# A change to a kernel

A Trainium2 kernel in Tile. Each change is traced through the code before it is run; then its result is given, and at the end why.

## The inputs

From the reference program:

~~~python
D_MODEL = 2048
BATCH = 1
SEQ = 512
DEPTH = 1
N_META = 16
CHUNK = 128
PAD = CHUNK - N_META
A_HEADS = 8
A_DK = 64
A_DV = 2 * A_DK
Q_W = A_HEADS * 2 * A_DK
V_W = A_HEADS * A_DV
D_SSM = D_MODEL
S_HEADDIM = 64
S_HEADS = D_SSM // S_HEADDIM
S_GROUPS = 4
S_HPG = S_HEADS // S_GROUPS
S_STATE = 128
S_CONV = 4
CONV_DIM = D_SSM + 2 * S_GROUPS * S_STATE
SPLIT_SIZES = [Q_W, Q_W, V_W, V_W, D_SSM, CONV_DIM, S_HEADS, D_MODEL, D_MODEL]
P_IN = sum(SPLIT_SIZES)
SPLIT_IDX = [int(v) for v in np.cumsum(SPLIT_SIZES)[:-1]]
EPS = 1e-6
NEG = -1e30
kernel_name = 'hybrid_diffattn_ssd_gated_merge'
_first_inputs = setup_inputs
_narrow_inputs = setup_inputs
~~~

The reference program's inputs, by name, type and shape:

~~~text
x: float32 [1, 512, 2048]
meta: float32 [16, 2048]
norm_g: float32 [1, 2048]
w_in: float32 [1, 2048, 13344]
conv_w: float32 [1, 4, 3072]
conv_b: float32 [1, 3072]
dt_bias: float32 [1, 32]
a_log: float32 [1, 32]
d_skip: float32 [1, 32]
ssm_norm_g: float32 [1, 2048]
lam_q1: float32 [1, 64]
lam_k1: float32 [1, 64]
lam_q2: float32 [1, 64]
lam_k2: float32 [1, 64]
subln_g: float32 [1, 128]
w_br_attn: float32 [1, 1024, 2048]
w_br_ssm: float32 [1, 2048, 2048]
w_out: float32 [1, 2048, 2048]
final_g: float32 [2048]
~~~

## The kernel

This version passes the check below. Parts that the changes do not touch are left out, as marked.

~~~python
from contextlib import ExitStack
import numpy as np
import concourse.bass as bass
import concourse.tile as tile
from concourse import mybir
from concourse._compat import with_exitstack
from concourse.masks import make_identity
F32 = mybir.dt.float32
F32R = mybir.dt.float32r
AF = mybir.ActivationFunctionType
ALU = mybir.AluOpType
PSUM = bass.MemoryType.PSUM
DRAM = bass.MemoryType.DRAM
P = 128
D = 2048
S = 512
M = 16
L = S + M
HL = L // 2
KT = D // P
NT = S // P
EPS = 1e-6
NH = 8
NG = 4
HPG = 8
LAM_INIT = 0.2
FAR = 1e33
MA_FIRST = 4
C_Q, C_K, C_V, C_G, C_Z, C_X = 0, 1024, 2048, 3072, 4096, 6144
C_B, C_C, C_DT, C_MA, C_MS = 8192, 8704, 9216, 9248, 11296
ORDER = ("P1", "P5", "P6", "P7", "P4", "P2", "P3")
K_IN = (list(range(8)), list(range(8, 16)))
K_ATT = ([0, 2, 4, 6], [1, 3, 5, 7])
K_SSM = ([4 * g + j for g in range(NG) for j in range(2)], [4 * g + 2 + j for g in range(NG) for j in range(2)])
def plan():
    def gate(name, i):
        return (name, i, "S", "in", [({"ma": C_MA, "ms": C_MS, "z": C_Z}[name] + 256 * i, 256)])
    jobs = [("ma", 0, "F", "in", [(C_MA, 256)]), ("dt", 0, "F", "dt", [(0, P)])]
    for h in range(NH):
        jobs.append(("qk", h, "S", "in", [(C_Q + P * h, P), (C_K + P * h, P)]))
        jobs.append(("vg", h, "S", "in", [(C_V + P * h, P), (C_G + P * h, P)]))
    jobs += [gate("ma", i) for i in range(1, MA_FIRST)]
    for g in range(NG):
        jobs.append(("bc", g, "S", "in", [(C_B + P * g, P), (C_C + P * g, P)]))
    for j in range(8):
        jobs.append(("xs", j, "S", "in", [(C_X + 256 * j, 256)]))
    rest = [("ma", i) for i in range(MA_FIRST, 8)] + [("ms", i) for i in range(8)]
    for g in range(NG):
        jobs += [gate("z", 2 * g), gate("z", 2 * g + 1)]
        for _ in range((2, 2, 2, 6)[g]):
            jobs.append(gate(*rest.pop(0)))
    for i in range(8):
        jobs.append(("ya", i, "F", "att", [(256 * i, 256)]))
    for i in range(8):
        jobs.append(("ys", i, "S", "ssm", [(256 * i, 256)]))
    for i in range(4):
        jobs.append(("out", i, "T", "out", [(512 * i, 512)]))
    return jobs
def halves(mat):
    return {"in": K_IN, "att": K_ATT, "ssm": K_SSM}[mat]
def pack_weights(mats):
    out = []
    for _, _, form, mat, cols in plan():
        w = mats[mat]
        w = np.concatenate([w[:, c:c + n] for c, n in cols], axis=1)
        w = w.reshape(-1, P, w.shape[1])
        if form == "S":
            k0, k1 = halves(mat)
            blocks = [w[k0, :, :P], w[k0, :, P:], w[k1, :, P:], w[k1, :, :P]]
            w = np.concatenate([b.transpose(1, 0, 2).reshape(P, -1) for b in blocks], axis=1)
            out.append(w.reshape(P, -1, 1024).transpose(1, 0, 2))
        else:
            kt = 1024 // w.shape[2]
            out.append(w.reshape(-1, kt, P, w.shape[2]).transpose(0, 2, 1, 3).reshape(-1, P, 1024))
    return np.ascontiguousarray(np.concatenate(out, axis=0))
@with_exitstack
def block_kernel(ctx, tc, t_in, out):
    nc = tc.nc
    act, dve, pool, pe, sp = nc.scalar, nc.vector, nc.gpsimd, nc.tensor, nc.sync
    wd = t_in["w_all"]
    jobs = plan()
    const = ctx.enter_context(tc.tile_pool(name="const", bufs=1))
    wp = ctx.enter_context(tc.tile_pool(name="wp", bufs=1))
    xb = ctx.enter_context(tc.tile_pool(name="xb", bufs=1))
    dram = ctx.enter_context(tc.tile_pool(name="dram", bufs=1, space=DRAM))
    pss = ctx.enter_context(tc.tile_pool(name="pss", bufs=1, space=PSUM))
    def side_ps():
        return pss.tile([P, 512], F32, tag="s", bufs=4, name="s_ps")
    def dense_ps():
        return psd.tile([P, 512], F32, tag="d", bufs=ps_bufs, name="d_ps")
    d_ths = dram.tile([KT, P, S], F32, name="d_ths")
    d_tha = dram.tile([KT, P, S], F32, name="d_tha")
    d_t1 = dram.tile([KT, P, S], F32, name="d_t1")
    d_yg = dram.tile([2, 2, P, 8, 256], F32, name="d_yg")
    d_oa = dram.tile([2, 2, P, 4, 256], F32, name="d_oa")
    d_acs = dram.tile([32, S], F32, name="d_acs")
    d_dt = dram.tile([32, L], F32, name="d_dt")
    d_x = dram.tile([24, P, L], F32, name="d_x")
    d_sz = dram.tile([KT, P, S], F32, name="d_sz")
    tiles_of = []
    n_tiles = 0
    for _, _, form, mat, _ in jobs:
        n = 2 if mat in ("att", "dt") else 8 if form == "T" else 4
        tiles_of.append(list(range(n_tiles, n_tiles + n)))
        n_tiles += n
    WB = 5
    wt = {}
    wstate = {"next": 0, "done": 0}
    def pump(most=1 << 30):
        while wstate["next"] < min(wstate["done"] + WB, n_tiles, most):
            i = wstate["next"]
            w = wp.tile([P, 1024], F32, tag="w", bufs=WB, name="w")
            sp.dma_start(w, wd[i])
            wt[i] = w
            wstate["next"] += 1
    def release(n=1):
        wstate["done"] += n
        pump()
    def split(src, n=512):
        h = wp.tile([P, 512], F32R, tag="wh", bufs=5, name="wh")
        l = wp.tile([P, 512], F32R, tag="wl", bufs=5, name="wl")
        act.activation(h[:, :n], src, AF.Copy)
        dve.tensor_tensor(l[:, :n], src, h[:, :n].bitcast(F32), ALU.subtract)
        return h, l
    def padd(dst, a, b):
        pool.tensor_tensor(dst, a, b, ALU.add)
    def psub(dst, a, b):
        pool.tensor_tensor(dst, a, b, ALU.subtract)
    def vsub(dst, a, b):
        dve.tensor_tensor(dst, a, b, ALU.subtract)
    def vadd(dst, a, b):
        dve.tensor_tensor(dst, a, b, ALU.add)
    def pmul(dst, a, b):
        pool.tensor_tensor(dst, a, b, ALU.mult)
    tasks, active = [], []
    pace = {"space": 4, "since": 1 << 30, "max": 3, "steps": 1}
    def run_side():
        pace["since"] += 1
        if tasks and len(active) < pace["max"] and pace["since"] >= pace["space"]:
            active.append(tasks.pop(0))
            pace["since"] = 0
        for g in list(active):
            if next(g, 0) is not None:
                active.remove(g)
    def drain():
        while tasks or active:
            run_side()
    xv = {}
    TOK = {"P1": "B11", "P5": "T1", "P6": "T2", "P7": "T3", "P4": "T4", "P2": "B21", "P3": "B22"}
    def strassen(ji, width, lo, dst, fin, add=None):
        mat = jobs[ji][3]
        kp = 4 if mat == "att" else 8
        nu = kp // 4
        st = {}
        add = add or padd
        def block(b, u):
            at = {"A11": 0, "A21": 1, "A22": 2, "A12": 3}[b] * nu + u
            return wt[tiles_of[ji][at // 2]][:, (at % 2) * 512:(at % 2 + 1) * 512]
        def sums(p, u):
            us = slice(u * 512, (u + 1) * 512)
            pump()
            if p == "P5":
                if u == 0:
                    st["S"] = wp.tile([P, 1024], F32, tag="S", bufs=1, name="S")
                padd(st["S"][:, us], block("A21", u), block("A22", u))
            elif p == "P6":
                psub(st["S"][:, us], st["S"][:, us], block("A11", u))
            elif p == "P7":
                psub(block("A21", u), block("A11", u), block("A21", u))
            elif p == "P3":
                psub(block("A12", u), block("A12", u), st["S"][:, us])
        def prep(p, u):
            pump()
            if p in ("P5", "P6"):
                return split(st["S"][:, u * 512:(u + 1) * 512])
            r = split(block({"P1": "A11", "P7": "A21", "P4": "A22", "P2": "A12", "P3": "A12"}[p], u))
            if u == nu - 1:
                release({"P7": 2, "P4": 1, "P3": 1}.get(p, 0))
            return r
        def ctile(tag):
            st[tag] = wp.tile([P, HL], F32, tag=tag, bufs=1, name=tag)
            return st[tag][:, :width]
        def quadrant(f, n, eng, a, b):
            d = dst(f, n)
            skip = width - d.shape[-1]
            eng(d, a[:, skip:width], b[:, skip:width])
            later(lambda: fin(f, n, d))
        def post(p, ps):
# ... lines 189 to 196 left out
            elif p == "P7":
                vadd(ctile("u3"), a, st["u2"][:, :width])
                quadrant(1, 1, add, st["u3"], st["c5"])
            elif p == "P4":
                quadrant(1, 0, vadd, a, st["u3"])
            elif p == "P2":
                quadrant(0, 0, vadd, a, st["c1"])
            else:
                quadrant(0, 1, vadd, a, st["u4"])
        def mm(p, u, h, l):
            if u == 0:
                st["ps"] = dense_ps()
            ps = st["ps"]
            xh, xl = xv[TOK[p]]
            for k in range(4):
                kk = 4 * u + k
                ks = slice(k * P, (k + 1) * P)
                for i, (a, x) in enumerate(((h, xh), (h, xl), (l, xh))):
                    pe.matmul(ps[:, :width], lhsT=a[:, ks], rhs=x[:, kk, lo:lo + width],
                              start=(kk == 0 and i == 0), stop=(kk == kp - 1 and i == 2))
            if u == nu - 1:
                later(lambda: post(p, ps))
        for p in ORDER:
            for u in range(nu):
                yield (lambda p=p, u=u: sums(p, u)), (lambda p=p, u=u: prep(p, u)), (lambda hl, p=p, u=u: mm(p, u, *hl))
    def plain(ji, evac, lo=0, width=256, banks=None):
        form, mat = jobs[ji][2], jobs[ji][3]
        nc_ = len(tiles_of[ji])
        st = {}
        def prep(c, u):
            pump()
            r = split(wt[tiles_of[ji][c]][:, u * 512:(u + 1) * 512])
            if u == 1:
                release(1)
            return r
        def tok(kk):
            if mat in ("att", "out"):
                return ("B11", "B12") if kk % 2 == 0 else ("B21", "B22"), kk // 2
            return ("B11", "B12") if kk < 8 else ("B21", "B22"), kk % 8
        def mm(c, u, h, l):
            first, last = c == 0 and u == 0, c == nc_ - 1 and u == 1
            if form == "T":
                if first:
                    st["b"] = [dense_ps() for _ in range(NT)]
                q, ki = tok(2 * c + u)
                for t in range(NT):
                    xh, xl = xv[q[t // 2]]
                    ts = slice(lo + (t % 2) * P, lo + (t % 2 + 1) * P)
                    for i, (a, b) in enumerate(((xh, h), (xl, h), (xh, l))):
                        pe.matmul(st["b"][t], lhsT=a[:, ki, ts], rhs=b,
                                  start=(first and i == 0), stop=(last and i == 2))
                    if last:
                        evac(t, st["b"][t])
                return
            nf = 1 if mat == "dt" else 2
            kt = 4 // nf
            if first:
                st["b"] = banks() if banks else [dense_ps() for _ in range(2 * nf)]
            for f in range(nf):
                for n in range(2):
                    b = st["b"][2 * f + n]
                    for k in range(kt):
                        q, ki = tok(2 * kt * c + kt * u + k)
                        xh, xl = xv[q[n]]
                        cs = slice(k * nf * P + f * P, k * nf * P + (f + 1) * P)
                        for i, (a, x) in enumerate(((h, xh), (h, xl), (l, xh))):
                            pe.matmul(b[:, :width], lhsT=a[:, cs], rhs=x[:, ki, lo:lo + width],
                                      start=(first and k == 0 and i == 0), stop=(last and k == kt - 1 and i == 2))
                    if last:
                        evac(f, n, b[:, :width])
        for c in range(nc_):
            for u in range(2):
                yield None, (lambda c=c, u=u: prep(c, u)), (lambda hl, c=c, u=u: mm(c, u, *hl))
    SUMS, LOOK = 2, 3
    summed, waiting, posts = [], [], []
    def later(fn, units=1):
        posts.append([units, fn])
    def run_posts():
        due, rest = [], []
        for e in posts:
            e[0] -= 1
            (rest if e[0] >= 0 else due).append(e)
        posts[:] = rest
        for _, fn in due:
            fn()
    def run_unit():
        hl, mm, beside, after = waiting.pop(0)
        mm(hl)
        run_posts()
        if after is not None:
            later(after, 6)
        if beside:
            for _ in range(pace["steps"]):
                run_side()
    def prepare():
        prep, *rest = summed.pop(0)
        waiting.append((prep(), *rest))
        if len(waiting) > LOOK:
            run_unit()
    def dense(units, beside=True, after=None, before=None):
        units = list(units)
        for i, (sums, prep, mm) in enumerate(units):
            if len(summed) >= SUMS:
                prepare()
            if before and i in before:
                before[i]()
            if sums:
                sums()
            summed.append((prep, mm, beside, after if i == len(units) - 1 else None))
    def flush_units():
        while summed:
            prepare()
        while waiting:
            run_unit()
    def flush():
        flush_units()
        while posts:
            run_posts()
    job_at = {(j[0], j[1]): ji for ji, j in enumerate(jobs)}
    def cload(name, shape, pl=None):
        t = (pl or const).tile(shape, F32, name=f"c_{name}")
        sp.dma_start(t, t_in[name])
        return t
    def xslot(pl, tag, shape):
        n = shape[0] * shape[1]
        t = pl.tile([P, 8 * (256 if pl is yp else HL)], F32R, tag=tag, bufs={"x": 8, "y": 6}[tag], name=tag)
        return t[:, :n].rearrange("p (k n) -> p k n", k=shape[0])
    def xsplit(dst, src, ks):
        h, l = dst
        act.activation(h[:, ks], src, AF.Copy)
        dve.tensor_tensor(l[:, ks], src, h[:, ks].bitcast(F32), ALU.subtract)
    gn = cload("norm_g", [P, KT])
    actx = ExitStack()
    yp = None
    ps_bufs = 3
    psd = actx.enter_context(tc.tile_pool(name="psd", bufs=1, space=PSUM))
    pso = actx.enter_context(tc.tile_pool(name="pso", bufs=1, space=PSUM))
    xt = actx.enter_context(tc.tile_pool(name="xt", bufs=1))
    gq = actx.enter_context(tc.tile_pool(name="gq", bufs=2))
    stx = ExitStack()
    st0 = stx.enter_context(tc.tile_pool(name="st0", bufs=1))
    for v in ("B11", "T1", "B22", "B21"):
        xv[v] = tuple(xslot(xb, "x", (8, HL)) for _ in range(2))
    for v in ("B12",):
        xv[v] = tuple(xslot(xt, "y", (8, HL)) for _ in range(2))
    quad = {}
    HK = (slice(0, 4), slice(4, 8))
    G = lambda v: gn[:, 0:8] if v[1] == "1" else gn[:, 8:16]
    def quad_load(pl, v, i, tag):
        q = pl.tile([P, 8, HL], F32, tag=tag, name=f"q_{v}")
        for ks in HK:
            sp.dma_start(q[:, ks], t_in["xT"][i, :, ks])
        return q
    for i, v in enumerate(("B11", "B12", "B22", "B21")):
        quad[v] = quad_load(st0, v, i, "q" + v)
        pump(i + 1)
    def gmul(eng, v, ks):
        q = quad[v][:, ks]
        g4 = G(v)[:, ks].unsqueeze(2).to_broadcast([P, 4, HL])
        if eng is act:
            for k in range(ks.start, ks.stop):
                act.activation(quad[v][:, k], quad[v][:, k], AF.Copy, scale=G(v)[:, k:k + 1])
        elif eng is pool:
            pmul(q, q, g4)
        else:
            dve.tensor_tensor(q, q, g4, ALU.mult)
    q11, q12, q22, q21 = (quad[v] for v in ("B11", "B12", "B22", "B21"))
    def raw(v, ks, eng):
        gmul(eng, v, ks)
        xsplit(xv[v], quad[v][:, ks], ks)
    def x_pair(va, vb, ks, ea, eb):
        raw(va, ks, ea)
        raw(vb, ks, eb)
    def x_t(v, d, p, m, eng):
        for ks in HK:
            eng.tensor_tensor(d[:, ks], p[:, ks], m[:, ks], ALU.subtract)
            xsplit(xv[v], d[:, ks], ks)
    ident = const.tile([P, P], F32, name="ident")
    make_identity(nc, ident)
    mhalf = const.tile([P, 8], F32, name="mhalf")
    pool.memset(mhalf, -0.5)
    rb = const.tile([P, 2, HL], F32, name="rb")
    r5 = const.tile([P, NT + 1], F32, name="r5")
    rh5 = const.tile([P, NT + 1], F32, name="rh5")
    ss = const.tile([P, NT + 1, 2], F32, name="ss")
    s5 = const.tile([P, NT + 1], F32, name="s5")
    nlam = const.tile([P, 1], F32, name="nlam")
    ls = const.tile([P, 2], F32, name="ls")
    gat = cload("subln_g", [P, 1])
    def token_scale():
        dve.memset(ss, 0.0)
        for t in range(NT):
            xw = xslot(xt, "y", (1, D))[:, 0].bitcast(F32)
            sp.dma_start(xw, t_in["x"][t * P:(t + 1) * P])
            for i in range(2):
                act.activation(xw[:, 1024 * i:1024 * (i + 1)], xw[:, 1024 * i:1024 * (i + 1)], AF.Square,
                               accum_out=ss[:, t, i:i + 1])
        for i in range(2):
            xw = wp.tile([P, 1024], F32, tag="S", bufs=1, name="S")[:M]
            sp.dma_start(xw, t_in["meta"][:, 1024 * i:1024 * (i + 1)])
            act.activation(xw, xw, AF.Square, accum_out=ss[:M, NT, i:i + 1])
        dve.tensor_reduce(s5, ss, mybir.AxisListType.X, ALU.add)
        dve.tensor_scalar(s5, s5, 1.0 / D, EPS, ALU.mult, ALU.add)
        pool.tensor_tensor(r5, s5, mhalf[:, :NT + 1], ALU.pow)
        dve.tensor_scalar(rh5, r5, 0.5, None, ALU.mult)
        ps = side_ps()
        for t in range(NT):
# ... lines 404 to 406 left out
        ps = side_ps()
        pe.matmul(ps[:, :M], lhsT=r5[:M, NT:NT + 1].to_broadcast([M, P]), rhs=ident[:M, :M],
                  start=True, stop=True)
        act.activation(rb[:, :, :8], ps[:, :M].rearrange("p (n t) -> p n t", n=2), AF.Copy)
        lv = st0.tile([P, 4, 64], F32, name="lv")
        sp.dma_start(lv, t_in["lam"])
        for i in range(2):
            dve.tensor_tensor(lv[:, i, :], lv[:, 2 * i, :], lv[:, 2 * i + 1, :], ALU.mult)
        dve.tensor_reduce(ls, lv[:, 0:2, :], mybir.AxisListType.X, ALU.add)
        act.activation(ls, ls, AF.Exp)
        dve.scalar_tensor_tensor(nlam, ls[:, 1:2], -LAM_INIT, ls[:, 0:1], ALU.add, ALU.subtract)
        dve.tensor_scalar(gat, gat, 0.5 * (1.0 - LAM_INIT), None, ALU.mult)
    def rbr(n):
        return rb[:, n, 8:]
    def to_natural(dst, d, n):
        pmul(dst[:, 8 * n:8 * n + 8], d[:, :8], rb[:, n, :8])
        pmul(dst[:, M + 256 * n:M + 256 * (n + 1)], d[:, 8:], rb[:, n, 8:])
    def gate_job(name, idx, spill):
        th = {}
        def dst(f, n):
            if f not in th:
                th[f] = gq.tile([P, S], F32, tag="gth", bufs=2, name="gth")
            return th[f][:, 256 * n:256 * (n + 1)]
        def fin(f, n, d):
            def squash():
                act.activation(d, d, AF.Tanh, scale=0.5)
                act.activation(d, d, AF.Copy, bias=1.0)
                if (f, n) in ((1, 0), (0, 1)):
                    sp.dma_start(spill[2 * idx + f], th[f])
            pmul(d, d, rbr(n))
            later(squash, 3)
        return strassen(job_at[name, idx], 256, 8, dst, fin, vadd)
    def copy_out(f, n, b):
        if n == 0:
            gath[f] = gq.tile([P, S], F32, tag="gth", bufs=2, name="gth")
        d = gath[f][:, 256 * n:256 * (n + 1)]
        if f == 0:
            act.activation(d, b, AF.Copy)
        else:
            dve.tensor_copy(d, b)
        def squash():
            act.activation(d, d, AF.Tanh, scale=0.5)
            act.activation(d, d, AF.Copy, bias=1.0)
            if n == 1:
                sp.dma_start(d_tha[f], gath[f])
        later(lambda: pmul(d, d, rbr(n)), 12)
        later(squash, 15)
    gath = {}
    dense(plain(job_at["ma", 0], copy_out, 8, 256, lambda: [dense_ps() for _ in range(3)] + [side_ps()]), before={
        0: lambda: x_pair("B11", "B12", HK[0], dve, act), 1: lambda: x_pair("B11", "B12", HK[1], dve, act),
        2: lambda: x_pair("B21", "B22", HK[0], dve, act), 3: lambda: x_pair("B21", "B22", HK[1], dve, act),
        4: lambda: x_t("T1", q11, q12, q11, dve),
        5: token_scale})
    dtc = st0.tile([P, L], F32, tag="xh", name="xh")[:32]
    def dt_out(f, n, b):
        act.activation(dtc[:, HL * n:HL * (n + 1)], b[:32], AF.Copy)
        def scaled():
            d = dtc[:, HL * n:HL * (n + 1)]
            dve.tensor_tensor(d, d, rb[:32, n], ALU.mult)
            sp.dma_start(d_dt[:, 8 * n:8 * n + 8], d[:, :8])
            sp.dma_start(d_dt[:, M + 256 * n:M + 256 * (n + 1)], d[:, 8:])
        later(scaled, 14)
    def late(v, d, p, m, eng):
        xv[v] = tuple(xslot(xt, "y", (8, HL)) for _ in range(2))
        x_t(v, d, p, m, eng)
    dense(plain(job_at["dt", 0], dt_out, 0, HL), before={
        0: lambda: late("T2", q11, q22, q11, dve), 1: lambda: late("T3", q12, q22, q12, pool)})
    flush_units()
    late("T4", q11, q21, q11, dve)
# ... lines 476 to 478 left out
    ab = atx.enter_context(tc.tile_pool(name="att", bufs=2))
    tb = ab.tile([P, 912], F32, tag="tb", bufs=1, name="tb")
# ... lines 481 to 484 left out
    def qk_job(hd, qT, kT):
        scale = -0.125 * 2.0 ** (hd + 1)
        def dst(f, n):
            if f == 0:
                return qT[:, 256 * n:256 * (n + 1)]
            return ab.tile([P, HL], F32, tag="ct", bufs=2, name="ct")
        def fin(f, n, d):
            if f == 0:
                dve.scalar_tensor_tensor(d, d, scale, rbr(n), ALU.mult, ALU.mult)
            else:
                to_natural(kT, d, n)
        return strassen(job_at["qk", hd], HL, 0, dst, fin)
    def vg_job(hd, vT, sg):
        def dst(f, n):
            if f == 1:
                return sg[:, 256 * n:256 * (n + 1)]
            return ab.tile([P, HL], F32, tag="ct", bufs=2, name="ct")
        def fin(f, n, d):
            if f == 1:
                th = ab.tile([P, 256], F32, tag="gt", bufs=2, name="gt")
                pmul(d, d, rbr(n))
                later(lambda: act.activation(th, d, AF.Tanh, scale=0.5), 3)
                later(lambda: dve.scalar_tensor_tensor(d, th, 1.0, d, ALU.add, ALU.mult), 4)
                return
            to_natural(vT, d, n)
        return strassen(job_at["vg", hd], HL, 0, dst, fin)
    def attn_rows(hd, i, qT, kT, vt, hs):
# ... lines 512 to 514 left out
        to = P * (3 - i)
        if i == 0:
            hs["sm"] = ab.tile([P, 2, NT], F32, tag="sm", bufs=2, name="sm")
            hs["o"] = pso.tile([P, NT, P], F32, tag="o", bufs=1, name="o_ps")
        sm, o_ps = hs["sm"], hs["o"]
        mn = ab.tile([P, 4], F32, tag="mn", bufs=3, name="mn")
        pr, pq = [], {}
        def scores(m):
            ms = slice(64 * m, 64 * m + 64)
            pq[m] = [side_ps()[:, :n0], side_ps()[:, :n - n0] if n > n0 else None]
            pe.matmul(pq[m][0], lhsT=qT[ms, i * P:(i + 1) * P], rhs=kT[ms, :n0], start=True, stop=True)
            if n > n0:
                pe.matmul(pq[m][1], lhsT=qT[ms, i * P:(i + 1) * P], rhs=kT[ms, n0:n], start=True, stop=True)
        def biased(m):
            s_ = ab.tile([P, L], F32, tag="sc", bufs=SC, name="sc")
            dve.tensor_tensor_reduce(out=s_[:, :n0], in0=pq[m][0], in1=tb[:, to:to + n0], scale=1.0,
                                     scalar=FAR, op0=ALU.add, op1=ALU.min, accum_out=mn[:, m:m + 1])
            if n > n0:
                dve.tensor_tensor_reduce(out=s_[:, n0:n], in0=pq[m][1], in1=tb[:, to + n0:to + n], scale=1.0,
                                         scalar=FAR, op0=ALU.add, op1=ALU.min, accum_out=mn[:, 2 + m:3 + m])
            pr.append(s_)
# ... lines 536 to 554 left out
        cc = ab.tile([P, 1], F32, tag="cc", bufs=2, name="cc")
# ... lines 556 to 560 left out
        at = ab.tile([P, 4, P], F32, tag="at", bufs=1, name="at")
        ax = ab.tile([M, P], F32, tag="ax", bufs=1, name="ax")
        ps = side_ps()
# ... lines 564 to 575 left out
    def attn_out(hd, sg, hs):
        for _ in range(4):
            yield
        sm, o_ps = hs["sm"], hs["o"]
        ssq = ab.tile([P, NT], F32, tag="ssq", bufs=2, name="ssq")
        r0 = ab.tile([P, NT], F32, tag="r0", bufs=2, name="r0")
        og = ab.tile([P, NT, P], F32, tag="og", bufs=1, name="og")
# ... lines 583 to 594 left out
        ps = side_ps()
# ... lines 596 to 601 left out
    def v_tokens(vT, vt):
        ps = side_ps()
        for j in range(4):
            pe.transpose(ps[:, j * P:(j + 1) * P], vT[:, j * P:(j + 1) * P], ident)
        px = side_ps()
        pe.transpose(px[:M, :P], vT[:, 4 * P:], ident)
        yield
        act.activation(vt[:, 0:4, :], ps, AF.Copy)
        act.activation(vt[:M, 4, :], px[:M, :P], AF.Copy)
        yield
    SC = 2
    def head_tasks(hd, qT, kT, vT, vt, sg):
        hs = {}
        tasks.append(v_tokens(vT, vt))
        for i in range(NT):
            tasks.append(attn_rows(hd, i, qT, kT, vt, hs))
        tasks.append(attn_out(hd, sg, hs))
    for hd in range(NH):
        qT = ab.tile([P, S], F32, tag="qT", bufs=2, name="qT")
        kT = ab.tile([P, L], F32, tag="kT", bufs=2, name="kT")
        vT = ab.tile([P, L], F32, tag="vT", bufs=1, name="vT")
        vt = ab.tile([P, 5, P], F32, tag="vt", bufs=2, name="vt")
        sg = ab.tile([P, S], F32, tag="sg", bufs=2, name="sg")
        dense(qk_job(hd, qT, kT))
        dense(vg_job(hd, vT, sg), after=lambda a=(hd, qT, kT, vT, vt, sg): head_tasks(*a))
# ... lines 627 to 631 left out
    with tc.tile_pool(name="conv", bufs=2) as sb:
# ... lines 633 to 636 left out
        def conv(raw, ft):
            v = sb.tile([P, L], F32, tag="cv", bufs=3, name="cv")
            th = sb.tile([P, L], F32, tag="cth", bufs=2, name="cth")
            def taps():
                for j in (2, 1, 0):
                    dve.scalar_tensor_tensor(v, raw[:, j:j + L], cw[:, ft, j:j + 1], v, ALU.mult, ALU.add)
            def gated():
                dve.scalar_tensor_tensor(v, th, 1.0, v, ALU.add, ALU.mult)
                sp.dma_start(d_x[ft], v)
            act.activation(v, raw[:, 3:3 + L], AF.Identity, scale=cw[:, ft, 3:4], bias=cb[:, ft:ft + 1])
            later(taps)
            later(lambda: act.activation(th, v, AF.Tanh), 2)
            later(gated, 3)
        def conv_job(ji, fts):
            raws = {}
            def dst(f, n):
                return sb.tile([P, HL], F32, tag="ct", bufs=3, name="ct")
            def fin(f, n, d):
                if f not in raws:
                    raws[f] = sb.tile([P, L + 3], F32, tag="raw", bufs=3, name="raw")
                    pool.memset(raws[f][:, 0:3], 0.0)
                to_natural(raws[f][:, 3:], d, n)
                if (f, n) in ((1, 0), (0, 1)):
                    later(lambda: conv(raws[f], fts[f]), 2)
            return strassen(ji, HL, 0, dst, fin)
        for g in range(NG):
            dense(conv_job(job_at["bc", g], [16 + g, 20 + g]))
        for j in range(8):
            dense(conv_job(job_at["xs", j], [2 * j, 2 * j + 1]))
        flush()
    sctx = ExitStack()
    ssc = sctx.enter_context(tc.tile_pool(name="ssc", bufs=1))
    sb = sctx.enter_context(tc.tile_pool(name="ssd", bufs=2))
    tri = ssc.tile([P, P], F32, name="tri")
    pool.memset(tri, 1.0)
    pool.affine_select(out=tri, in_=tri, compare_op=ALU.is_ge, fill=0.0, base=0,
                       pattern=[[1, P]], channel_multiplier=-1)
    ones = ssc.tile([P, 1], F32, name="ones")
    pool.memset(ones, 1.0)
    gss = cload("ssm_g", [P, KT], ssc)
    dtb = cload("dt_bias", [P, 32], ssc)
    al = cload("a_log", [P, 32], ssc)
    dsk = cload("d_skip", [P, KT], ssc)
    dtx = sb.tile([P, 8 * P], F32, tag="mm", bufs=2, name="mm")[:32, :L]
    sp.dma_start(dtx, d_dt)
    dtk = ssc.tile([P, 5, 32], F32, name="dtk")
    acs = ssc.tile([P, 5, 32], F32, name="acs")
    eac = ssc.tile([P, 5, 32], F32, name="eac")
    dec = ssc.tile([P, 5, 32], F32, name="dec")
    dds = ssc.tile([P, 5, 32], F32, name="dds")
    x5, e5, s5_, q5 = eac, dec, dds, acs
    dve.memset(x5, 0.0)
    ps = side_ps()
    pe.transpose(ps[:M, 0:32], dtx[:, :M], ident[:32, :32])
    for c in range(NT):
        pe.transpose(ps[:, 32 * (c + 1):32 * (c + 2)], dtx[:, M + c * P:M + (c + 1) * P], ident[:32, :32])
    dve.tensor_tensor(x5[:M, 0, :], ps[:M, 0:32], dtb[:M], ALU.add)
    dve.tensor_tensor(x5[:, 1:, :], ps[:, 32:160].rearrange("p (c h) -> p c h", c=NT),
                      dtb.unsqueeze(1).to_broadcast([P, NT, 32]), ALU.add)
    act.activation(e5, x5, AF.Abs)
    act.activation(e5, e5, AF.Exp, scale=-1.0)
    dve.tensor_scalar(s5_, e5, 2.0, None, ALU.add)
    dve.reciprocal(s5_, s5_)
    dve.tensor_tensor(s5_, s5_, e5, ALU.mult)
# ... lines 701 to 713 left out
    ps = side_ps()
# ... lines 715 to 722 left out
    ps = side_ps()
    for c in range(NT):
        pe.transpose(ps[:32, c * P:(c + 1) * P], acs[:, c + 1, :], ident)
    acT = sb.tile([P, 8 * P], F32, tag="mm", bufs=2, name="mm")[:32, :S]
    act.activation(acT, ps[:32, :], AF.Copy)
    sp.dma_start(d_acs, acT)
    def z_job(idx):
        th, sz = {}, {}
        def dst(f, n):
            if f not in sz:
                sz[f] = gq.tile([P, S], F32, tag="gth", bufs=2, name="gth")
            return sz[f][:, 256 * n:256 * (n + 1)]
        def fin(f, n, d):
            t = sb.tile([P, 256], F32, tag="zt", bufs=1, name="zt")
            def gated():
                dve.scalar_tensor_tensor(d, t, 1.0, d, ALU.add, ALU.mult)
                if (f, n) in ((1, 0), (0, 1)):
                    sp.dma_start(d_sz[2 * idx + f], sz[f])
            dve.scalar_tensor_tensor(d, d, 0.5, rbr(n), ALU.mult, ALU.mult)
            later(lambda: act.activation(t, d, AF.Tanh), 2)
            later(gated, 3)
        return strassen(job_at["z", idx], 256, 8, dst, fin, vadd)
    def ssd_group(g):
        hs = slice(g * HPG, (g + 1) * HPG)
        fs_ = slice(4 * g, 4 * g + 4)
        def bc(ap2):
            return ap2.unsqueeze(2).to_broadcast([ap2.shape[0], HPG, 64])
        def v3(ap2):
            return ap2.rearrange("p (h d) -> p h d", h=HPG)
        def load(c):
# ... lines 753 to 755 left out
            r["x"] = sb.tile([P, 4, P], F32, tag="lx", bufs=2, name="lx")
            r["bc"] = sb.tile([P, 2, P], F32, tag="lb", bufs=2, name="lb")
# ... lines 758 to 760 left out
            if c > 0:
                r["mm"] = sb.tile([P, HPG, P], F32, tag="mm", bufs=2, name="mm")
# ... lines 763 to 765 left out
        def chunk(c):
# ... lines 767 to 784 left out
            xc = sb.tile([P, 512], F32, tag="xc", bufs=1, name="xc")
            act.activation(xc[:n], ps[:n], AF.Copy)
            if c < NT:
                btok = sb.tile([P, P], F32, tag="btok", bufs=1, name="btok")
                act.activation(btok[:n], pb[:n, 0:P], AF.Copy)
            if c > 0:
                cbm = sb.tile([P, P], F32, tag="cbm", bufs=1, name="cbm")
                dve.tensor_tensor(cbm, pb[:, P:2 * P], tri, ALU.mult)
                xdt = sb.tile([P, 512], F32, tag="xdt", bufs=1, name="xdt")
# ... lines 794 to 800 left out
            if c < NT:
                xdd = sb.tile([P, 512], F32, tag="xdd", bufs=1, name="xdd")
# ... lines 803 to 808 left out
            if c > 0:
                gz = sb.tile([P, 4, P], F32, tag="lz", bufs=2, name="lz")
# ... lines 811 to 814 left out
            if c < NT:
                st_ps = side_ps()
                pe.matmul(st_ps, lhsT=btok[:n], rhs=xdd[:n], start=True, stop=True)
                s_new = sb.tile([P, 512], F32, tag="state", bufs=2, name="state")
# ... lines 819 to 822 left out
            if c > 0:
                y = sb.tile([P, 512], F32, tag="y", bufs=1, name="y")
# ... lines 825 to 851 left out
            pq = pso.tile([P, P], F32, tag="o", bufs=1, name="n_ps")
            pe.matmul(pq[:, 0:1], lhsT=y[:, :P], rhs=ones, start=True, stop=True)
            yield
            sq = sb.tile([P, 1], F32, tag="sq", bufs=2, name="sq")
# ... lines 856 to 858 left out
            pr = pso.tile([P, P], F32, tag="o", bufs=1, name="n_ps")
# ... lines 860 to 871 left out
    def att_quarter(v):
        s_ = xslot(xb, "x", (8, 256))
        xatt[v] = (s_[:, 0:4], s_[:, 4:8])
        for o in (slice(0, 2), slice(2, 4)):
            xsplit(xatt[v], oq[v][:, o], o)
# ... lines 877 to 887 left out
    yst = actx.enter_context(tc.tile_pool(name="yst", bufs=1))
    for v, (kh, t) in (("B11", (0, 0)), ("B12", (0, 1)), ("B21", (1, 0)), ("B22", (1, 1))):
        oq[v] = yst.tile([P, 4, 256], F32, name=f"oq{v}")
        sp.dma_start(oq[v], d_oa[kh, t])
    name, i = rest[-1]
    dense(gate_job(name, i, d_ths), before={8 + j: (lambda v=v: att_quarter(v))
                                            for j, v in enumerate(("B11", "B12", "B21", "B22"))})
# ... lines 895 to 898 left out
    psd = ctx.enter_context(tc.tile_pool(name="psd2", bufs=1, space=PSUM))
    yp = ctx.enter_context(tc.tile_pool(name="yp", bufs=1))
    gp = ctx.enter_context(tc.tile_pool(name="gp", bufs=2))
    def mtile(name):
        return yp.tile([P, 8, 256], F32, tag="m", bufs=4, name=name)
    def ya_job(idx):
        t = {}
        def evac(f, n, b):
            if n == 0:
                t[f] = gp.tile([P, S], F32, tag=("cth", "cv")[idx % 2], bufs=2, name="cth")
                sp.dma_start(t[f], d_tha[2 * idx + f])
            d = t[f][:, 256 * n:256 * (n + 1)]
            dve.tensor_tensor(d, b, d, ALU.mult)
            if n == 1:
                sp.dma_start(d_t1[2 * idx + f], t[f])
        return plain(job_at["ya", idx], evac)
    def ys_job(idx, mq):
        t = {}
        def dst(f, n):
            if f not in t:
                t[f] = (gp.tile([P, S], F32, tag="cth", bufs=2, name="cth"),
                        gp.tile([P, S], F32, tag="cv", bufs=2, name="cv"))
                sp.dma_start(t[f][0], d_ths[2 * idx + f])
                sp.dma_start(t[f][1], d_t1[2 * idx + f])
            return mq[f, n][:, idx]
        def fin(f, n, d):
            ns = slice(256 * n, 256 * (n + 1))
            pmul(d, d, t[f][0][:, ns])
            vadd(d, d, t[f][1][:, ns])
        return strassen(job_at["ys", idx], 256, 0, dst, fin, vadd)
    xy = {v: tuple(xslot(yp, "y", (8, 256)) for _ in range(2)) for v in ("B11", "T1", "T2")}
    def ssm_operands():
        parts = [slice(0, 4), slice(4, 8)]
        qs = []
        for kh, t in ((0, 0), (0, 1), (1, 1), (1, 0)):
            qs.append(mtile("yq"))
            for o in parts:
                sp.dma_start(qs[-1][:, o], d_yg[kh, t][:, o])
                yield
        y11, y12, y22, y21 = qs
        for v, d, (p, m) in (("B11", y11, (None, None)), ("T1", y11, (y12, y11)), ("T2", y11, (y22, y11)),
                             ("T3", y12, (y22, y12)), ("T4", y11, (y21, y11)), ("B21", y21, (None, None)),
                             ("B22", y22, (None, None))):
            if v not in xy:
                xy[v] = tuple(xslot(xb, "x", (8, 256)) for _ in range(2))
            for o in parts:
                if p is not None:
                    (psub if v in ("T3", "T2") else vsub)(d[:, o], p[:, o], m[:, o])
                xsplit(xy[v], d[:, o], o)
                yield
    prep_ys = ssm_operands()
    tasks.append(prep_ys)
    for i in range(8):
        dense(ya_job(i))
    flush()
    drain()
    xv.update(xy)
    mq = {fn: mtile(f"mq{fn[0]}{fn[1]}") for fn in ((1, 1), (1, 0), (0, 0), (0, 1))}
    merged = {}
    def merged_parts(v, *parts):
        if v not in merged:
            merged[v] = tuple(xslot(xb, "x", (8, 256)) if v == "B22" else xslot(yp, "y", (8, 256))
                              for _ in range(2))
        m = mq[int(v[1]) - 1, int(v[2]) - 1]
        for o in parts:
            xsplit(merged[v], m[:, o], o)
    QV = ("B11", "B12", "B21", "B22")
    early = {7 + 2 * j: (lambda v=v: merged_parts(v, slice(0, 3), slice(3, 6))) for j, v in enumerate(QV)}
    for i in range(8):
        dense(ys_job(i, mq), before=early if i == 7 else None)
    flush()
    for k in (6, 7):
        for v in QV:
            merged_parts(v, slice(k, k + 1))
    xv.update(merged)
    fgs = xb.tile([P, 8 * HL], F32R, tag="x", bufs=8, name="fg")
    fg = fgs[:, :D].bitcast(F32)
    sp.dma_start(fg, t_in["final_g"])
    res = [yp.tile([P, D], F32, tag="m", bufs=4, name=f"res{t}") for t in range(NT)]
    fs = [gp.tile([P, 4], F32, tag=f"fs{t}", bufs=1, name=f"fs{t}") for t in range(NT)]
    fr = [gp.tile([P, 1], F32, tag=f"fr{t}", bufs=1, name=f"fr{t}") for t in range(NT)]
    def out_job(idx):
        cs = slice(idx * 512, (idx + 1) * 512)
        def evac(t, b):
            xr = gp.tile([P, 512], F32, tag="cth", bufs=2, name="xr")
            sp.dma_start(xr, t_in["x"][t * P:(t + 1) * P, cs])
            dve.scalar_tensor_tensor(res[t][:, cs], b, 0.5, xr, ALU.mult, ALU.add)
            act.activation(xr, res[t][:, cs], AF.Square, accum_out=fs[t][:, idx:idx + 1])
            if idx == 3:
                dve.tensor_reduce(fr[t], fs[t], mybir.AxisListType.X, ALU.add)
                dve.tensor_scalar(fr[t], fr[t], 1.0 / D, EPS, ALU.mult, ALU.add)
                pool.tensor_tensor(fr[t], fr[t], mhalf[:, 0:1], ALU.pow)
                for j in range(4):
                    js = slice(j * 512, (j + 1) * 512)
                    dve.scalar_tensor_tensor(res[t][:, js], res[t][:, js], fr[t], fg[:, js], ALU.mult, ALU.mult)
                    sp.dma_start(out[t * P:(t + 1) * P, js], res[t][:, js])
        return evac
    for i in range(4):
        dense(plain(job_at["out", i], out_job(i)))
    flush()
def _laid_out(inp):
    a = {k: np.asarray(v) for k, v in inp.items()}
    w_in = a["w_in"][0]
    x = a["x"][0]
    hT = [np.concatenate([a["meta"][8 * n:8 * n + 8], x[256 * n:256 * n + 256]], axis=0).T.reshape(KT, P, HL)
          for n in range(2)]
    xT = np.stack([hT[n][k:k + 8].transpose(1, 0, 2) for k, n in ((0, 0), (0, 1), (8, 1), (8, 0))])
    o = {
        "w_all": pack_weights({"in": w_in, "dt": np.pad(w_in[:, C_DT:C_DT + 32], ((0, 0), (0, P - 32))), "att": a["w_br_attn"][0], "ssm": a["w_br_ssm"][0], "out": a["w_out"][0]}),
        "xT": xT,
        "x": x,
        "meta": a["meta"],
        "norm_g": a["norm_g"][0].reshape(KT, P).T,
        "conv_w": a["conv_w"][0].reshape(4, 24, P).transpose(2, 1, 0),
        "conv_b": a["conv_b"][0].reshape(24, P).T,
        "dt_bias": np.broadcast_to(a["dt_bias"][0], (P, 32)),
        "a_log": np.broadcast_to(a["a_log"][0], (P, 32)),
        "d_skip": np.repeat(a["d_skip"][0], 64).reshape(KT, P).T,
        "ssm_g": a["ssm_norm_g"][0].reshape(KT, P).T,
        "subln_g": a["subln_g"][0].reshape(P, 1),
        "lam": np.broadcast_to(np.stack([a["lam_q1"][0], a["lam_k1"][0], a["lam_q2"][0], a["lam_k2"][0]]), (P, 4, 64)),
        "final_g": np.broadcast_to(a["final_g"], (P, D)),
    }
    return {k: np.ascontiguousarray(v) for k, v in o.items()}
def kernel(**inputs):
    import concourse.bacc as bacc
    from concourse.bass_utils import run_bass_kernel_spmd
    nc = bacc.Bacc("TRN2", target_bir_lowering=False, num_devices=1)
    arrays, t_in = {}, {}
    for name, a in _laid_out(inputs).items():
        arrays[f"in_{name}"] = a
        t_in[name] = nc.dram_tensor(f"in_{name}", a.shape, mybir.dt.from_np(a.dtype), kind="ExternalInput").ap()
    out = nc.dram_tensor("out_0", (S, D), F32, kind="ExternalOutput").ap()
    with tile.TileContext(nc, schedule_with_timeline_sim=True) as tc:
        block_kernel(tc, t_in, out)
    r = run_bass_kernel_spmd(nc, [arrays], core_ids=[0])
    return r.results[0]["out_0"].reshape(1, S, D)
~~~

## The check

Each version is built for the chip and then run in the instruction-level simulator with its race detector on. The run must end, and the outputs must be finite and agree with the reference within bounds. A version can fail by a data race, a semaphore race, a deadlock, NaN or inf, wrong values, a read of memory that it has not written, or a refusal by the build. The simulator fills memory that was never written with NaN and refuses most reads of bytes that still belong to an earlier tile. Tile gives a tile its slot at its first write; tiles of one tag take their slots in the order in which the code first writes them, while other ready work may be reordered; a deadlock over slots is found when the kernel is built. The race detector takes semaphore waits and drains, with what follows from them, as order. Queue order serves between TensorE's matmuls and transposes, except in the row-tile case below; on another engine it does not order a compute instruction's write after an earlier compute instruction's read, whatever the distance. It also counts as data races, when nothing orders them, two engines on one PSUM bank and 32-partition quadrant, reads included; two matmuls from different row tiles of one tiling mode into one bank and quadrant; and two Pool instructions in which different Q7 cores both read or both write the same 16 partitions, the cores being counted from each operand's start partition. A wait on an engine's compute instruction covers its earlier compute instructions. Most reads of SBUF or PSUM bytes last written under another tensor's name are refused, padding included.

## Change 1, to the kernel above

~~~diff
--- before.py
+++ after.py
@@ -19,6 +19,7 @@
 HL = L // 2
 KT = D // P
 NT = S // P
+OUT = (KT, P, S)
 EPS = 1e-6
 NH = 8
 NG = 4
@@ -31,6 +32,7 @@
 ORDER = ("P1", "P5", "P6", "P7", "P4", "P2", "P3")
 K_IN = (list(range(8)), list(range(8, 16)))
 K_ATT = ([0, 2, 4, 6], [1, 3, 5, 7])
+K_OUT = (list(range(0, KT, 2)), list(range(1, KT, 2)))
 K_SSM = ([4 * g + j for g in range(NG) for j in range(2)], [4 * g + 2 + j for g in range(NG) for j in range(2)])
 def plan():
     def gate(name, i):
@@ -53,11 +55,11 @@
         jobs.append(("ya", i, "F", "att", [(256 * i, 256)]))
     for i in range(8):
         jobs.append(("ys", i, "S", "ssm", [(256 * i, 256)]))
-    for i in range(4):
-        jobs.append(("out", i, "T", "out", [(512 * i, 512)]))
+    for i in range(8):
+        jobs.append(("out", i, "S", "out", [(256 * i, 256)]))
     return jobs
 def halves(mat):
-    return {"in": K_IN, "att": K_ATT, "ssm": K_SSM}[mat]
+    return {"in": K_IN, "att": K_ATT, "ssm": K_SSM, "out": K_OUT}[mat]
 def pack_weights(mats):
     out = []
     for _, _, form, mat, cols in plan():
@@ -100,7 +102,7 @@
     tiles_of = []
     n_tiles = 0
     for _, _, form, mat, _ in jobs:
-        n = 2 if mat in ("att", "dt") else 8 if form == "T" else 4
+        n = 2 if mat in ("att", "dt") else 4
         tiles_of.append(list(range(n_tiles, n_tiles + n)))
         n_tiles += n
     WB = 5
@@ -220,7 +222,7 @@
             for u in range(nu):
                 yield (lambda p=p, u=u: sums(p, u)), (lambda p=p, u=u: prep(p, u)), (lambda hl, p=p, u=u: mm(p, u, *hl))
     def plain(ji, evac, lo=0, width=256, banks=None):
-        form, mat = jobs[ji][2], jobs[ji][3]
+        mat = jobs[ji][3]
         nc_ = len(tiles_of[ji])
         st = {}
         def prep(c, u):
@@ -230,24 +232,11 @@
                 release(1)
             return r
         def tok(kk):
-            if mat in ("att", "out"):
+            if mat == "att":
                 return ("B11", "B12") if kk % 2 == 0 else ("B21", "B22"), kk // 2
             return ("B11", "B12") if kk < 8 else ("B21", "B22"), kk % 8
         def mm(c, u, h, l):
             first, last = c == 0 and u == 0, c == nc_ - 1 and u == 1
-            if form == "T":
-                if first:
-                    st["b"] = [dense_ps() for _ in range(NT)]
-                q, ki = tok(2 * c + u)
-                for t in range(NT):
-                    xh, xl = xv[q[t // 2]]
-                    ts = slice(lo + (t % 2) * P, lo + (t % 2 + 1) * P)
-                    for i, (a, b) in enumerate(((xh, h), (xl, h), (xh, l))):
-                        pe.matmul(st["b"][t], lhsT=a[:, ki, ts], rhs=b,
-                                  start=(first and i == 0), stop=(last and i == 2))
-                    if last:
-                        evac(t, st["b"][t])
-                return
             nf = 1 if mat == "dt" else 2
             kt = 4 // nf
             if first:
@@ -373,6 +362,8 @@
             xsplit(xv[v], d[:, ks], ks)
     ident = const.tile([P, P], F32, name="ident")
     make_identity(nc, ident)
+    ones = const.tile([P, 1], F32, name="ones")
+    pool.memset(ones, 1.0)
     mhalf = const.tile([P, 8], F32, name="mhalf")
     pool.memset(mhalf, -0.5)
     rb = const.tile([P, 2, HL], F32, name="rb")
@@ -430,7 +421,7 @@
         def fin(f, n, d):
             def squash():
                 act.activation(d, d, AF.Tanh, scale=0.5)
-                act.activation(d, d, AF.Copy, bias=1.0)
+                act.activation(d, d, AF.Copy, scale=0.5, bias=0.5)
                 if (f, n) in ((1, 0), (0, 1)):
                     sp.dma_start(spill[2 * idx + f], th[f])
             pmul(d, d, rbr(n))
@@ -446,7 +437,7 @@
             dve.tensor_copy(d, b)
         def squash():
             act.activation(d, d, AF.Tanh, scale=0.5)
-            act.activation(d, d, AF.Copy, bias=1.0)
+            act.activation(d, d, AF.Copy, scale=0.5, bias=0.5)
             if n == 1:
                 sp.dma_start(d_tha[f], gath[f])
         later(lambda: pmul(d, d, rbr(n)), 12)
@@ -671,8 +662,6 @@
     pool.memset(tri, 1.0)
     pool.affine_select(out=tri, in_=tri, compare_op=ALU.is_ge, fill=0.0, base=0,
                        pattern=[[1, P]], channel_multiplier=-1)
-    ones = ssc.tile([P, 1], F32, name="ones")
-    pool.memset(ones, 1.0)
     gss = cload("ssm_g", [P, KT], ssc)
     dtb = cload("dt_bias", [P, 32], ssc)
     al = cload("a_log", [P, 32], ssc)
@@ -954,47 +943,82 @@
     drain()
     xv.update(xy)
     mq = {fn: mtile(f"mq{fn[0]}{fn[1]}") for fn in ((1, 1), (1, 0), (0, 0), (0, 1))}
-    merged = {}
-    def merged_parts(v, *parts):
-        if v not in merged:
-            merged[v] = tuple(xslot(xb, "x", (8, 256)) if v == "B22" else xslot(yp, "y", (8, 256))
-                              for _ in range(2))
-        m = mq[int(v[1]) - 1, int(v[2]) - 1]
+    m11, m12, m21, m22 = mq[0, 0], mq[0, 1], mq[1, 0], mq[1, 1]
+    xo = {}
+    def out_operand(v, *parts):
+        if v not in xo:
+            xo[v] = tuple(xslot(yp, "y", (8, 256)) if v in ("B11", "T1", "T2") else xslot(xb, "x", (8, 256))
+                          for _ in range(2))
+        d, p, m = {"B11": (m11, None, None), "T1": (m11, m12, m11), "T2": (m11, m22, m11),
+                   "T3": (m12, m22, m12), "T4": (m11, m21, m11), "B21": (m21, None, None),
+                   "B22": (m22, None, None)}[v]
         for o in parts:
-            xsplit(merged[v], m[:, o], o)
-    QV = ("B11", "B12", "B21", "B22")
-    early = {7 + 2 * j: (lambda v=v: merged_parts(v, slice(0, 3), slice(3, 6))) for j, v in enumerate(QV)}
+            if p is not None:
+                (psub if v in ("T2", "T3") else vsub)(d[:, o], p[:, o], m[:, o])
+            xsplit(xo[v], d[:, o], o)
+    most, tail = (slice(0, 3), slice(3, 6)), (slice(6, 8),)
+    early = {7 + 2 * j: (lambda v=v: out_operand(v, *most)) for j, v in enumerate(("B11", "T1", "T2", "T3"))}
     for i in range(8):
         dense(ys_job(i, mq), before=early if i == 7 else None)
     flush()
-    for k in (6, 7):
-        for v in QV:
-            merged_parts(v, slice(k, k + 1))
-    xv.update(merged)
-    fgs = xb.tile([P, 8 * HL], F32R, tag="x", bufs=8, name="fg")
-    fg = fgs[:, :D].bitcast(F32)
-    sp.dma_start(fg, t_in["final_g"])
-    res = [yp.tile([P, D], F32, tag="m", bufs=4, name=f"res{t}") for t in range(NT)]
-    fs = [gp.tile([P, 4], F32, tag=f"fs{t}", bufs=1, name=f"fs{t}") for t in range(NT)]
-    fr = [gp.tile([P, 1], F32, tag=f"fr{t}", bufs=1, name=f"fr{t}") for t in range(NT)]
+    def late_operands(*vs):
+        for v in vs:
+            out_operand(v, *(tail if v in ("B11", "T1", "T2", "T3") else (slice(0, 4), slice(4, 8))))
+            xv[v] = xo[v]
+    fg = cload("final_g", [P, KT], gp)
+    sqa = gp.tile([P, 2, 256], F32, tag="cv", bufs=2, name="sqa")
+    sqs = gp.tile([P, 2, 256], F32, tag="cv", bufs=2, name="sqs")
+    pool.memset(sqa, 0.0)
+    res = []
     def out_job(idx):
-        cs = slice(idx * 512, (idx + 1) * 512)
-        def evac(t, b):
-            xr = gp.tile([P, 512], F32, tag="cth", bufs=2, name="xr")
-            sp.dma_start(xr, t_in["x"][t * P:(t + 1) * P, cs])
-            dve.scalar_tensor_tensor(res[t][:, cs], b, 0.5, xr, ALU.mult, ALU.add)
-            act.activation(xr, res[t][:, cs], AF.Square, accum_out=fs[t][:, idx:idx + 1])
-            if idx == 3:
-                dve.tensor_reduce(fr[t], fs[t], mybir.AxisListType.X, ALU.add)
-                dve.tensor_scalar(fr[t], fr[t], 1.0 / D, EPS, ALU.mult, ALU.add)
-                pool.tensor_tensor(fr[t], fr[t], mhalf[:, 0:1], ALU.pow)
-                for j in range(4):
-                    js = slice(j * 512, (j + 1) * 512)
-                    dve.scalar_tensor_tensor(res[t][:, js], res[t][:, js], fr[t], fg[:, js], ALU.mult, ALU.mult)
-                    sp.dma_start(out[t * P:(t + 1) * P, js], res[t][:, js])
-        return evac
-    for i in range(4):
-        dense(plain(job_at["out", i], out_job(i)))
+        if idx % 2 == 0:
+            res.append(yp.tile([P, 4, S], F32, tag="m", bufs=4, name="res"))
+        xr = []
+        for f in range(2):
+            xr.append(gp.tile([P, 2, 256], F32, tag="cth", bufs=2, name="xr"))
+            h, k = divmod(2 * idx + f, 8)
+            for n in range(2):
+                sp.dma_start(xr[f][:, n], t_in["xT"][{0: n, 1: 3 - n}[h], :, k, 8:])
+        def dst(f, n):
+            return res[-1][:, 2 * (idx % 2) + f, 256 * n:256 * (n + 1)]
+        def fin(f, n, d):
+            ft = 2 * idx + f
+            sq = sqs[:, (f + n) % 2]
+            ends = idx == 7 and f == 0
+            add = vadd if ends else padd
+            def summed():
+                add(sqa[:, n], sqa[:, n], sq)
+                act.activation(d, d, AF.Copy, scale=fg[:, ft:ft + 1])
+                if ends:
+                    final(n)
+            add(d, d, xr[f][:, n])
+            later(lambda: act.activation(sq, d, AF.Square), 2)
+            later(summed, 3)
+        return strassen(job_at["out", idx], 256, 0, dst, fin, vadd)
+    def final(n):
+        fr = gp.tile([P, 2], F32, tag="fr", bufs=2, name="fr")
+        rf = gp.tile([P, 256], F32, tag="rf", bufs=1, name="rf")
+        ps = side_ps()
+        for j in range(2):
+            pe.matmul(ps[:, j:j + 1], lhsT=sqa[:, n, j * P:(j + 1) * P], rhs=ones, start=True, stop=True)
+        dve.tensor_scalar(fr, ps[:, 0:2], 1.0 / D, EPS, ALU.mult, ALU.add)
+        pool.tensor_tensor(fr, fr, mhalf[:, 0:2], ALU.pow)
+        def spread():
+            pb = side_ps()
+            for j in range(2):
+                pe.matmul(pb[:, j * P:(j + 1) * P], lhsT=fr[:, j:j + 1].to_broadcast([P, P]), rhs=ident,
+                          start=True, stop=True)
+            act.activation(rf, pb[:, :256], AF.Copy)
+            ns = slice(256 * n, 256 * (n + 1))
+            for q, (a, b, eng) in ((0, (0, 2, pool)), (1, (0, 4, dve)), (0, (2, 4, pool)), (2, (0, 4, dve)),
+                                   (3, (0, 4, dve))):
+                r = res[q][:, a:b, ns]
+                eng.tensor_tensor(r, r, rf.unsqueeze(1).to_broadcast([P, b - a, 256]), ALU.mult)
+                sp.dma_start(out[4 * q + a:4 * q + b, :, ns].rearrange("f p t -> p f t"), r)
+        later(spread, 2)
+    early = {0: ("B11", "T1"), 1: ("T2",), 2: ("T3",), 3: ("T4",), 5: ("B21",), 7: ("B22",)}
+    for i in range(8):
+        dense(out_job(i), before={k: (lambda v=v: late_operands(*v)) for k, v in early.items()} if i == 0 else None)
     flush()
 def _laid_out(inp):
     a = {k: np.asarray(v) for k, v in inp.items()}
@@ -1017,7 +1041,7 @@
         "ssm_g": a["ssm_norm_g"][0].reshape(KT, P).T,
         "subln_g": a["subln_g"][0].reshape(P, 1),
         "lam": np.broadcast_to(np.stack([a["lam_q1"][0], a["lam_k1"][0], a["lam_q2"][0], a["lam_k2"][0]]), (P, 4, 64)),
-        "final_g": np.broadcast_to(a["final_g"], (P, D)),
+        "final_g": a["final_g"].reshape(KT, P).T,
     }
     return {k: np.ascontiguousarray(v) for k, v in o.items()}
 def kernel(**inputs):
@@ -1028,8 +1052,8 @@
     for name, a in _laid_out(inputs).items():
         arrays[f"in_{name}"] = a
         t_in[name] = nc.dram_tensor(f"in_{name}", a.shape, mybir.dt.from_np(a.dtype), kind="ExternalInput").ap()
-    out = nc.dram_tensor("out_0", (S, D), F32, kind="ExternalOutput").ap()
+    out = nc.dram_tensor("out_0", OUT, F32, kind="ExternalOutput").ap()
     with tile.TileContext(nc, schedule_with_timeline_sim=True) as tc:
         block_kernel(tc, t_in, out)
     r = run_bass_kernel_spmd(nc, [arrays], core_ids=[0])
-    return r.results[0]["out_0"].reshape(1, S, D)
+    return np.ascontiguousarray(r.results[0]["out_0"].reshape(D, S).T).reshape(1, S, D)
~~~

### Trace

1. Hunks in order.
- `OUT` and `K_OUT` are added. Jobs "out" become 8 of form "S", 256 columns wide, and `halves` gains "out".
- `tiles_of` gives "out" 4 weight tiles each. The "T" branch leaves `plain`.
- `ones` moves from `ssc` to `const`.
- The gates spill `0.5*tanh+0.5` to `d_ths` and `d_tha`.
- `out_operand` replaces `merged_parts`: in-place differences in the mq tiles (tag "m"), with splits in tags "y" and "x".
- `fg` is now [P, KT] in `gp`. `sqa` and `sqs` take tag "cv", `res` holds [P,4,S] tiles in tag "m", and `xr` takes tag "cth".
- `final` adds `fr`, `rf` and two side banks. The output becomes (KT,P,S), transposed on the host.

2. Weights: do the counts agree? One out job has 2048 x 256 elements, and a tile has 128 x 1024, so 4 tiles per job. Eight jobs make 32 tiles, as the former 4 x 8 did. In `strassen`, kp = 8 and nu = 2, so each block is two 512-wide pieces and `at` runs 0..7 over 4 tiles. Releases are 2+1+1 = 4. Closed.

3. K order: `ys_job` writes `mq[f, n][:, idx]`, which is feature tile 2*idx+f. mq[0,·] holds the even tiles and mq[1,·] the odd, matching `K_OUT`. Closed.

4. Scale: formerly `b * 0.5 + xr` with gates tanh+1. Now each gate carries 0.5 and `add(d, d, xr[f][:, n])` has no factor. Both spills, `d_tha` (`copy_out` and `gate_job`) and `d_ths`, are changed; `z_job` has its own arithmetic. ScalarE computes func(scale*in+bias), as the Trainium skill's ScalarE page says, giving 0.5*tanh+0.5. Closed.

5. Early operands: is a slot overwritten while a ys matmul still has to be written? In `dense` at iteration i, `prepare` preps unit i-2 and `run_unit` runs unit i-5. At 7 unit 2 has run, so P1 (units 0,1) is past B11. At 9 unit 4 has run, past T1 (2,3); at 11 unit 6, past T2 (4,5); at 13 unit 8, past T3 (6,7). Columns 0..5 of mq come from jobs 0..5, finished long before. Job 7 still looks up the old `xv`, since `xv[v] = xo[v]` is set only in `late_operands`. Closed.

6. In-place chain: m11 is split for B11, then becomes m12-m11, then m22-m11, and at T4 m21-m11. m12 becomes m22-m12 after T1 used it. This matches the `ssm_operands` table. The tail (columns 6,7) keeps the same order at units 0,0,1,2. T4 at 3 takes both halves of m11, all T2 by then. First matmul reads: unit 0 at iteration 5, and unit 8 (T4) at iteration 13. Closed.

7. Tag "m": the four mq tiles are last read by iteration 7 of out job 0 (`7: ("B22",)`). `res[0]` is first written by the P7 post, around iteration 13. Four res tiles need four slots, and all come free. No cycle.

8. Tag "cth": `out_job(idx)` writes two `xr` DMAs while the former job's `fin` calls are still to come. Could that be a deadlock over slots? The new DMA needs the release of the old `xr`, whose readers depend only on old operands and weights in other tags. Other ready work may go first. No cycle appears. `xr` is a local list, so late `fin` calls of job idx-1 still read their own tiles.

9. `res` is not local: `dst` says `return res[-1][:, 2 * (idx % 2) + f, ...]`. Is `res[-1]` still the job's own tile when `dst` is called? `quadrant` calls `dst(f, n)` within `post`, and `post` is deferred by `later`. The append stands in the body of `out_job`, executed when `dense(out_job(i))` evaluates its argument. No `flush` separates jobs.

10. Run it. Job 0: append, len 1. Job 1: odd, no append, so job 0's late posts use `res[0]`. Correct. Job 1's loop ends at iteration 13, where unit 8 has run. A post queued at unit 7 with count 1 goes to 0 in the same `run_posts` and is due at unit 8, so P7's (1,1) is placed in `res[0][:, 3, 256:512]`. Unit 9 (P4's last) runs only at iteration 0 of job 2, so P4, P2 and P3 posts come later.

11. Before that, `out_job(2)` executes `res.append(...)`, len 2. Then job 1's P4 post calls `dst(1, 0)` with idx 1: `res[1][:, 3, 0:256]`. P2 gives `res[1][:, 2, 0:256]`, and P3 gives `res[1][:, 2, 256:512]`. These belong to `res[0]`. The same happens at job 3 to 4 (into `res[2]`) and at job 5 to 6 (into `res[3]`). Job 7 has no append after it, so its writes go to `res[3]` as intended.

12. What remains unwritten: in `res[0]`, slot 2 entirely and slot 3 columns 0..255; no later call names `res[0]`. In `res[1]` and `res[2]` those places are filled by the preceding pair's data instead. The left-out lines of `post` cannot move `dst` ahead of the append, since the P4, P2 and P3 calls are printed and run in `post`.

13. Who reads the hole? `spread` for n=0 goes over (0, (0,2)), (1, (0,4)), (0, (2,4)). The third takes `r = res[0][:, 2:4, 0:256]` as input of the Pool multiply. Those bytes were never written under `res`; the slot last held an mq tile. That is a refused read on every schedule.

14. Remaining: `sqa` sums use d values right after they are made, so the statistics are unaffected. In `final`, fp32 `sqa` as lhsT with `ones` gives token columns, and the second `start=True` in the bank clears bits, not data, as the Trainium skill's PSUM page states, with nothing accumulating. `fr` broadcast against `ident` spreads it, from SBUF operands. Pool reads only `res`, `rf`, `fr`, `mhalf`, all in SBUF. `xT` index {n, 3-n} matches the stack order (0,0),(0,1),(8,1),(8,0), and `8:` skips meta. `gp` grows by about 1 KiB for `rf`, while the per-t `fs` and `fr` tiles go. `ones` is written before its readers.

15. Weighing: one certain fault, the late-bound `res[-1]`. It leaves three quarter-blocks of `res[0]` unwritten and misplaces others. Misplaced values would also be wrong, but the refused read of `res[0]` comes before any comparison. The forecast is a read of bytes that the tile never wrote.

Verdict before the run: it reads memory that it has not written, or goes out of bounds (chance of passing: 3 in 100).

### Result

The version read memory that it had not written, or went out of bounds.

~~~text
RuntimeError: Attempt to read data for sbuf tensor res_21120 (id: 3223) accessed memory that's potentially conflicting with
  - mq01_18860 (line 892, id: 2875)
~~~

## Trying a fix

Steps 9 to 13 found this fault. `res_21120` is likely `res[0]`, and `mq01_18860` (line 892, id 2875) the earlier tag "m" tile in its slot. A repair must bind every late write to its own job's tile; `res[idx // 2]` does so in one line.

~~~diff
--- before.py
+++ after.py
@@ -981,5 +981,5 @@
                 sp.dma_start(xr[f][:, n], t_in["xT"][{0: n, 1: 3 - n}[h], :, k, 8:])
         def dst(f, n):
-            return res[-1][:, 2 * (idx % 2) + f, 256 * n:256 * (n + 1)]
+            return res[idx // 2][:, 2 * (idx % 2) + f, 256 * n:256 * (n + 1)]
         def fin(f, n, d):
             ft = 2 * idx + f
~~~

Jobs 2q and 2q+1 now write all four feature slots of `res[q]` whenever their posts run, and the append has already happened by then. No tile, space or tag order changes; `res[1]`, `res[2]` and `res[3]` are merely first written later. The remaining risk is a fault hidden so far: the early `xr` slots of tag "cth", the final statistics, or the transposed output. Steps 4 to 8 and 14 hold on those points, so a pass is likely. Chance of passing: 89 in 100.

The patched version passed the check.

The run confirms that binding each write to `res[idx // 2]` is enough, and that no second fault that the check finds was hidden behind it; the patched version was not run on a chip. The patch cures the fault: the program now writes other tiles, with no added wait, and gives up nothing of the change. A local name bound to `res[-1]` in the body of `out_job`, after the `if` that appends, would serve as well (not run). "Steps 4 to 8 and 14 hold" takes in a miscount of DMAs in step 8 and a clause of step 14, on what Pool reads, that is true of `final` only.

## Why change 1 failed

The rule is from the code: a name inside a deferred closure is looked up when the closure runs, so an append made in between changes what it finds. The refusal itself comes from the check's ownership rule for bytes. Before the change all four `res` tiles were made ahead of the jobs, and `evac` named them by a fixed `res[t]`, so the time of the call did not matter.

A chip would be harmed too: stale mq values would be scaled and stored in job 1's place, and three of the four blocks in the places of jobs 3 and 5 would be those of jobs 1 and 3 (not run).

The trace in hindsight. Steps 9 to 13 decided it; the unit count (unit 8 at iteration 13, unit 9 in the next job) recounts correctly. Step 8 miscounts in "writes two `xr` DMAs": `out_job` fills two `xr` tiles with four DMAs, one for each `f` and `n`. Step 14's "Pool reads only `res`, `rf`, `fr`, `mhalf`" is true of `final` but false of the change as a whole: through `padd` Pool also reads `xr`, `sqa` and `sqs`, and through `psub` the mq tiles, all in SBUF. The patched version passed, which settles the doubts of steps 7 and 8 over slots of "m" and "cth", and the scale, operand order and statistics of steps 4, 6 and 14. Part of `post` is left out, but the calls used for P7, P4, P2 and P3 are printed.

To carry over. Where a job's work is deferred past the creation of the next job, check each closure that looks up shared state such as `res[-1]` at call time: count which deferred calls run after the next append.
